# A change to a kernel

A Trainium2 kernel in raw Bass. Each change is traced through the code before it is run; then its result is given, and at the end why.

## The inputs

From the reference program:

~~~python
D_MODEL = 1024
BATCH = 1
SEQ = 128
DEPTH = 2
DEC_BATCH = 1
DEC_SEQ = 512
PAST_LEN = 128
GRID_W = 64
EPS = 1e-6
N_MOD = 6
SSD_HEADDIM = 64
SSD_HEADS = D_MODEL // SSD_HEADDIM
SSD_INNER = SSD_HEADS * SSD_HEADDIM
SSD_GROUPS = 2
SSD_STATE = 128
SSD_CONV_W = 3
SSD_CHUNK = 128
SSD_XBC = SSD_INNER + 2 * SSD_GROUPS * SSD_STATE
SC_WIDTH = D_MODEL
SC_CONV_W = 3
MIX0_IN = SSD_INNER + SSD_XBC + 2 * SSD_HEADS + 3 * SC_WIDTH
MIX0_OUT = SSD_INNER + SC_WIDTH
NA_HEAD_DIM = 64
NA_HEADS = D_MODEL // NA_HEAD_DIM
NA_INNER = NA_HEADS * NA_HEAD_DIM
NA_KH = 8
NA_KW = 16
Q_BLOCK = 128
D_FF = ((8 * D_MODEL // 3 + 255) // 256) * 256
FFN_CONV_W = 3
N_SSD_LAYERS = (DEPTH + 1) // 2
N_NA_LAYERS = DEPTH // 2
kernel_name = 'hybrid_ssd_conv_natten_prefix_dit_step'
~~~

The reference program's inputs, by name, type and shape:

~~~text
x_prompt: float32 [1, 128, 1024]
x_sample: float32 [1, 512, 1024]
state_ssd: float32 [1, 1, 2, 16, 64, 128]
cache_k: float32 [1, 1, 128, 16, 64]
cache_v: float32 [1, 1, 128, 16, 64]
c: float32 [1, 1024]
c_ctx: float32 [1024]
ada_w: float32 [2, 1024, 6144]
ada_b: float32 [2, 6144]
norm_mix_g: float32 [2, 1024]
norm_ffn_g: float32 [2, 1024]
ssd_w_in: float32 [1, 1024, 5664]
ssd_conv_w: float32 [1, 3, 1536]
ssd_conv_b: float32 [1, 1536]
ssd_dt_bias: float32 [1, 2, 16]
ssd_a_log: float32 [1, 2, 16]
ssd_d: float32 [1, 2, 16]
ssd_norm_g: float32 [1, 1024]
sc_conv_w: float32 [1, 3, 1024]
mix0_w_out: float32 [1, 2048, 1024]
na_w_qkv: float32 [1, 1024, 3072]
na_rpb: float32 [1, 16, 15, 31]
na_w_out: float32 [1, 1024, 1024]
ffn_w_gate: float32 [2, 1024, 2816]
ffn_w_up: float32 [2, 1024, 2816]
ffn_conv_w: float32 [2, 3, 2816]
ffn_w_down: float32 [2, 2816, 1024]
final_norm_g: float32 [1024]
~~~

## The kernel

This version passes the check below. Parts that the changes do not touch are left out, as marked.

~~~python
from contextlib import ExitStack, contextmanager
import concourse.bass as bass
from concourse import mybir
F32 = mybir.dt.float32
F32R = mybir.dt.float32r
I32 = mybir.dt.int32
ALU = mybir.AluOpType
ACT = mybir.ActivationFunctionType
P = 128
D = 1024
C = D // P
NCTX, NLAT = 128, 512
PAD = 4
LAT0 = NCTX + PAD
T = LAT0 + NLAT
# ... lines 16 to 19 left out
LC = NLAT // P
NC = LC + 1
EPS = 1e-6
GRID_W = 64
ROWS = NLAT // GRID_W
# ... lines 25 to 28 left out
BIG = 1e30
# ... lines 30 to 34 left out
KINDS = 5
K_DA, K_SUM, K_DT, K_END, K_DEC = range(KINDS)
RAW, RING = 2, 4
MODS = 6
# ... lines 39 to 44 stand in the diff
SECS = DEPTH * MODS
ADA_N = 512
IN_SLOTS = 12
MIX_SLOTS = 4 * C
OUT_SLOTS = 2 * C
QKV_SLOTS = 3 * C
# ... lines 51 to 54 left out
FFN_SLOTS = 2 * FC + 2 * 2 * C
SLOT_FFN = [SLOT_OUT + OUT_SLOTS, SLOT_OUT + OUT_SLOTS + FFN_SLOTS + QKV_SLOTS + NA_SLOTS]
SLOT_QKV = SLOT_FFN[0] + FFN_SLOTS
SLOT_NA = SLOT_QKV + QKV_SLOTS
# ... lines 59 to 61 left out
FFN_TILES = 2 * FC + 2 * C
TILE_FFN = [TILE_OUT + C, TILE_OUT + C + FFN_TILES + QKV_SLOTS + C]
TILE_QKV = TILE_FFN[0] + FFN_TILES
TILE_NA = TILE_QKV + QKV_SLOTS
# ... lines 66 to 73 left out
BTYPE = [0, 1, 1, 2]
# ... lines 75 to 94 left out
def trunk(nc, x_prompt, x_sample, state_ssd, cache_k, cache_v, c, c_ctx, ada_w, ada_b, norm_mix_g, norm_ffn_g,
# ... lines 96 to 98 left out
    x_dram = nc.dram_tensor("x_spill", [P, C * T], F32, kind="Internal").ap()
    tab_dram = nc.dram_tensor("bias_table", [HEADS, DR * TABW], F32, kind="Internal").ap()
    with ExitStack() as ctx:
        def sb(name, shape, dt=F32):
            return ctx.enter_context(nc.sbuf_tensor(name, shape, dt))
        def sem(name):
            return ctx.enter_context(nc.semaphore(name))
# ... lines 106 to 114 left out
        ident = sb("ident", [P, P])
# ... lines 116 to 132 left out
        root_t, rinv_t = roots[:, 0], roots[:, 1]
# ... lines 134 to 186 left out
        mbuf = mix("mbuf", [P, 5, NLAT])
        cs = mix("cs", [P, 4, NLAT])
# ... lines 189 to 213 left out
        TQ = NLAT + NCTX
        kt = at("kt", 0, [P, C * TQ])
        qt = at("qt", C * TQ * 4, [P, C * TQ])
        vwin = at("vwin", 2 * C * TQ * 4, [P, 8 * P])
        spread_sums = at("spread_sums", 2 * C * TQ * 4, [P, TQ])
        kct = at("kct", 2 * C * TQ * 4 + 2 * TQ * 4, [P, C * P])
        na_at = [X0]
        def na(name, shape, dt=F32):
            n = 4
            for s in shape[1:]:
                n *= s
            t = at(name, na_at[0], shape, dt)
            na_at[0] += (n + 31) // 32 * 32
            return t
        bias = na("bias", [P, 2, 3, 384])
        vs = na("vs", [P, TQ])
        ao = vs
        sums = na("sums", [P, 2 * C * NC])
        nmax = na("nmax", [P, 2, 2])
        rsum = na("rsum", [P, 2, NC, 2])
        win = na("win", [P, 2, ROWS, 48])
        vtok = na("vtok", [P, 8, D])
        vc = na("vc", [P, D])
        kc = na("kc", [P, D])
        sp_ = na("sp", [P, 2, 2, 384])
        ptb = na("ptb", [P, 2, 2, 384])
        outs = nc.alloc_sbuf_tensor_at("outs", [P, NC, D], F32, offset=outs_at)
        gx = at("gx", N0 + 2 * ROW, [P, 2, T])
        ps = ctx.enter_context(nc.psum_tensor("ps", [P, 8, 512], F32))
        S = {n: sem(n) for n in (
            "raw_loaded0 raw_loaded1 high_split low_split slot_used tile_free0 tile_free1 params_loaded "
            "tokens_loaded table_loaded table_stored consts_ready table_ready dskip_loaded par_transposed "
            "par_ready first_loaded0 first_loaded1 first_loaded2 first_loaded3 first_loaded4 first_loaded5 "
# ... lines 247 to 253 stand in the diff
            "conv_tanh scale_ready act_free ffn_mid ffn_up ffn_conv ffn_gelu ffn_ready ffn_high yb_ready q_ready keys_ready keys_turned keys_out v_windowed v_transposed v_taken "
            "caches_loaded kc_transposed kc_ready attn_copied scores_ready scores_taken probs_ready pt_ready "
            "pt_copied_act pt_copied_dve o_ready sums_inverted sums_spread sums_copied lat_scaled ctx_scaled o_high o_low win_loaded0 win_loaded1 bias_ready "
            "gx_ready gx_turned out_copied token_sums token_roots out_scaled stored k_stored dve act pool").split()}
# ... lines 258 to 264 left out
        BLOCKS = C * NC
        ON_ACT = [True for n in range(BLOCKS)]
# ... lines 267 to 270 left out
        block = ctx.enter_context(nc.Block())
# ... lines 272 to 279 left out
        def _(sp):
# ... lines 281 to 311 left out
            sp.dma_start(x_dram, x[:]).then_inc(S["x_spilled"], 16)
# ... lines 313 to 333 left out
            sp.wait_ge(S["x_spilled"], 16)
            sp.wait_ge(S["act_ready"], C)
# ... lines 336 to 379 left out
            for s in range(4):
                weights(SLOT_QKV, 0, s, rows(w_qkv, 0, C, QKV[0] + s * P))
            for s in range(2):
                sp.wait_ge(S[f"tile_free{s}"], TILE_QKV // 2)
            sp.dma_start(x_dram, x[:]).then_inc(S["x_spilled"], 16)
# ... lines 385 to 390 left out
            def qkv_weights(part, i):
                for s in range(4):
                    weights(SLOT_QKV + part * C, i, s, rows(w_qkv, 0, C, QKV[part] + (4 * i + s) * P))
            qkv_weights(0, 1)
            sp.wait_ge(S["act_ready"], 4 * C)
            sp.wait_ge(S["squares_summed"], 4)
            sp.wait_ge(S["x_spilled"], 32)
            sp.wait_ge(S["table_stored"], 16)
            sp.dma_start(kc[:], cache_k[0, 0].rearrange("s h d -> s (h d)")).then_inc(S["caches_loaded"], 16)
            sp.dma_start(vc[:], cache_v[0, 0].rearrange("s h d -> s (h d)")).then_inc(S["caches_loaded"], 16)
# ... lines 401 to 406 left out
            for s in range(4):
                weights(SLOT_NA, 0, s, rows(w_no, 0, C, s * P))
            with sp.Fori(0, C - 1) as i:
                for hh in range(2):
# ... lines 411 to 419 stand in the diff
            for q, n in enumerate(OUT_DVE):
                sp.wait_ge(S["out_scaled"], q + 1)
                dst = y_sample[0, n * P:n * P + P, :] if n < LC else y_prompt[0]
                sp.dma_start(dst, outs[:, n, :]).then_inc(S["stored"], 16)
        @block.gpsimd
        def _(pool):
            st = Steps(pool, S["pool"])
            g = nc.gpsimd
            st.did(g.memset(ident[:], 0.0))
# ... lines 429 to 434 left out
            g.affine_select(out=ident[:], in_=ident[:], compare_op=ALU.not_equal, fill=1.0, base=0, pattern=[[-1, P]], channel_multiplier=1)
# ... lines 436 to 441 left out
            def low(b, i, s):
                pool.wait_ge(S["high_split"], b + s + 1 + 4 * i)
                g.tensor_tensor(w_lo[:, s], raw[:, s % RAW], w_hi[:, s], ALU.subtract).then_inc(S["low_split"], 1)
            for s in range(RAW):
                low(SLOT_IN, 0, s)
            for s in range(RAW, 4):
                low(SLOT_IN, 0, s)
            with pool.Fori(0, SLOT_FFN[0] // 4) as i:
                for s in range(4):
                    low(SLOT_IN + 4, i, s)
            with pool.Fori(0, (SLOT_QKV - SLOT_FFN[0]) // 4) as i:
                for s in range(4):
                    low(SLOT_FFN[0] + 4, i, s)
            with pool.Fori(0, (SLOT_NA - SLOT_QKV) // 4 - 1) as i:
# ... lines 456 to 465 stand in the diff
                        pool.wait_ge(S["scores_taken"], 2 * (NC * (i - 1) + LC - 1) + hh + 1)
                    for t in range(3):
                        dst = bias[:, hh, t, 0:256].rearrange("p (k r c) -> p k r c", k=2, r=ROWS)
                        w = win[:, hh, :, TSTART[t]:TSTART[t] + SPAN].rearrange("p r (k c) -> p k r c", k=2)
# ... lines 470 to 475 stand in the diff
            with pool.Fori(0, (ALL_SLOTS - SLOT_FFN[1]) // 4 - 1) as i:
                for s in range(4):
                    low(SLOT_FFN[1] + 4, i, s)
# ... lines 479 to 481 left out
        def _(pe):
# ... lines 483 to 506 left out
            def whole_tile(b, i, s, tb, per, k, norm=None, frees=False, between=None, before=None):
                slot_ready(b, i, s)
                tile_free(tb, per, i, k)
                if norm is not None:
                    before = ("act_ready", C * norm + 1)
                if between is None:
                    mm = half_slot(k % 2, s, range(C), act_hi, act_lo, True, True, before=before, frees=frees)
                else:
                    half_slot(k % 2, s, range(C // 2), act_hi, act_lo, True, False, before=before)
                    between()
                    mm = half_slot(k % 2, s, range(C // 2, C), act_hi, act_lo, False, True, before=before)
                mm.then_inc(S["slot_used"], 1)
            def norm_stats(n):
                bank = 7
# ... lines 521 to 523 left out
                token_sums(bank, P).then_inc(S["squares_summed"], 1)
            def token_sums(bank, off):
                for n in range(NC):
                    c0 = LAT0 + n * P if n < LC else 0
                    mm = t.matmul(ps[:, bank, off + 2 * n:off + 2 * n + 2], acc[:, c0:c0 + P], ones[:, 0:2], start=True, stop=True)
                return mm
# ... lines 530 to 539 stand in the diff
                    whole_tile(b, 0, s, tb, 4, s, norm=n if s == 0 else None, between=(lambda: norm_spread(n)) if s == 1 else None)
                    if s == 0:
                        norm_stats(n)
                    if after is not None:
                        after(s)
            def ada_step(bank, step, q):
                pe.wait_ge(S["ada_loaded"], 16 * step + 16)
                for k in range(2):
                    for b in range(2):
                        g = ADA_COLS * (2 * k + b)
                        mm = t.matmul(ps[g:g + ADA_COLS, bank, :], csil_w[:, 2 * q + k, :], ada[:, k, b * ADA_N:b * ADA_N + ADA_N],
                                      start=(q == 0), stop=(q == ADA_STEPS - 1))
                mm.then_inc(S["ada_used"], 1)
            def ada_columns(bank, col):
                for n in range(ADA_N // P):
                    mm = t.matmul(ps[:, bank, col + 4 * n:col + 4 * n + 4], arow[:, n * P:n * P + P], sel[:], start=True, stop=True)
# ... lines 556 to 558 left out
            for n, r in enumerate((112, 120, 3 * FC, 3 * FC)):
                mm = t.transpose(ps[:, 4, n * P:n * P + r], prow[0:r, n, :], ident[0:r, 0:r])
# ... lines 561 to 563 left out
            for s in range(C):
                if s >= 2:
                    pe.wait_ge(S["x_copied"], s - 1)
                for n in range(LC):
                    t.transpose(ps[:, 5 + s % 2, n * P:n * P + P], tok[:, n, s * P:s * P + P], ident[:])
                t.transpose(ps[:, s % 2, 0:P], tok[:, LC, s * P:s * P + P], ident[:]).then_inc(S["x_transposed"], 1)
# ... lines 570 to 578 left out
            picks = ident[:].rearrange("p (b q) -> p b q", b=4)[:, :, 0:2]
# ... lines 580 to 582 left out
            pe.wait_ge(S["wdt_ready"], 1)
            pe.wait_ge(S["mod_ready"], 1)
            for k in range(C):
                pe.wait_ge(S["act_ready"], k + 1)
# ... lines 587 to 591 left out
                if k == C - 1:
                    mm.then_inc(S["dt_summed"], 1)
# ... lines 594 to 601 left out
            mm.then_inc(S["dt_summed"], 1)
            for s in range(1, 4):
                whole_tile(SLOT_IN, 0, s, 0, 4, s)
            pe.wait_ge(S["sc_ready"], 1)
# ... lines 606 to 610 left out
            mm.then_inc(S["sums_ready"], 1)
            def group_scores(g):
                for n in range(NC):
                    c0 = LAT0 + n * P if n < LC else 0
                    bank, off = (5, n * P) if n < LC else (7, 0)
                    t.matmul(ps[:, bank, off:off + P], bc[:, g, c0:c0 + P], bc[:, 2 + g, c0:c0 + P], start=True, stop=True)
                    bank = 6 if n < LC else 4
                    mm = t.transpose(ps[:, bank, off:off + P], bc[:, g, c0:c0 + P], ident[:])
                mm.then_inc(S["group_summed"], 1)
            for s in range(4):
                whole_tile(SLOT_IN + 4, 0, s, 4, 4, s)
            pe.wait_ge(S["sc_ready"], 2)
            pe.wait_ge(S["sums_exp"], 1)
            pe.wait_ge(S["xin_ready"], 4)
            for n in range(LC):
                bank, off = 4 + 3 * (n // 2), P + n % 2 * P
# ... lines 627 to 635 left out
            def mixer_pair(j0, i, more=True):
# ... lines 637 to 665 left out
                t.transpose(ps[:, 4, 2 * P:3 * P], h0[:, 1, :], ident[:]).then_inc(S["ctok_ready"], 1)
# ... lines 667 to 746 left out
            def ffn(lay):
                b, tb, ready = SLOT_FFN[lay], TILE_FFN[lay], lay * FC
                for f0, nf in FPARTS:
                    if f0 == 0:
                        first_tiles((2, 4)[lay], b, tb)
                    with pe.Fori(1 if f0 == 0 else 0, nf // 2) as i:
                        for s in range(4):
                            whole_tile(b, i, s, tb, 4, s)
                    b, tb, ready = b + 2 * nf, tb + 2 * nf, ready + nf
                    def down_tile(i, m, between=None):
                        k = m % 2
                        for q in range(2):
# ... lines 759 to 761 left out
                            elif between is not None:
                                between()
# ... lines 764 to 770 left out
                    else:
                        down_tile(0, 0)
                        with pe.Fori(0, C // 2 - 1) as i:
                            for m in (1, 2):
                                down_tile(i, m, between=lambda: turn_out(i, m - 1))
                        down_tile(C // 2 - 1, 1, between=lambda: turn_out(C // 2 - 1, 0))
                        turn_out(C // 2 - 1, 1)
                    b, tb = b + 2 * C, tb + C
            def turn_out(i, k):
# ... lines 780 to 782 left out
                for n in range(LC):
                    t.transpose(ps[:, 4 + k, n * P:n * P + P], gx[:, k, LAT0 + n * P:LAT0 + n * P + P], ident[:])
                t.transpose(ps[:, 6 + k, 0:P], gx[:, k, 0:NCTX], ident[:]).then_inc(S["gx_turned"], 1)
            ffn(0)
            def v_windows(i, s):
                pe.wait_ge(S["v_windowed"], 4 * i + s + 1)
                pe.wait_ge(S["v_taken"], 4 * i + s + 1)
                bank = 4 + 2 * (s % 2)
                for w in range(8):
                    mm = t.transpose(ps[:, bank + w // 4, (w % 4) * P:(w % 4) * P + P], vwin[:, w * P:w * P + P], ident[:])
                mm.then_inc(S["v_transposed"], 1)
            first_tiles(3, SLOT_QKV, TILE_QKV, after=lambda s: v_windows(0, s - 1) if s > 0 else None)
# ... lines 795 to 816 stand in the diff
                    pe.wait_ge(S[f"tile_free{n}"], TILE_NA // 2)
                if n > 0:
                    pe.wait_ge(S["scores_taken"], 2 * n - 1)
                if b == 0:
                    pe.wait_ge(S["q_ready"], i + 1)
                if n == 0:
                    pe.wait_ge(S["kc_ready"], 1)
                if b < LC:
                    for h in range(2):
                        hp = slice(64 * h, 64 * h + 64)
                        src = kt[hp, i * TQ + WIN[b]:i * TQ + WIN[b] + NLAT - GRID_W + SPAN]
                        grid = bass.AP(tensor=src.tensor, offset=src.offset, ap=[src.ap[0], [QW, 2], [GRID_W, ROWS], [1, QW]])
                        t.matmul(ps[:, (2 * n + h) % 3, 0:256], qt[hp, i * TQ + b * P:i * TQ + b * P + P], grid, start=True, stop=True)
                for h in range(2):
                    hp = slice(64 * h, 64 * h + 64)
# ... lines 832 to 837 stand in the diff
                    if n >= 1:
                        sem_, count = copied(n - 1, h)
                        pe.wait_ge(S[sem_], count)
                    for k in range(3) if n % NC < LC else [2]:
                        mm = t.transpose(ps[:, 3 + h, k * P:k * P + P], sp_[:, n % 2, h, k * P:k * P + P], ident[:])
                    mm.then_inc(S["pt_ready"], 1)
            def values(n):
# ... lines 845 to 850 left out
                if b == LC and i == 0:
                    pe.wait_ge(S["keys_out"], 1)
                if b == LC and i >= 1:
                    pe.wait_ge(S["ctx_scaled"], i)
                for k in range(3) if b < LC else [2]:
                    for h in range(2):
                        cols = slice(i * P + 64 * h, i * P + 64 * h + 64)
                        lhs = vtok[:, 7, cols] if b == LC else vc[:, cols] if k == 2 else vtok[:, WIN[b] // 8 + 2 * k, cols]
# ... lines 859 to 861 left out
            def spread_rows(i, ctx):
                pe.wait_ge(S["sums_inverted"], 2 * i + ctx + 1)
                if ctx:
# ... lines 865 to 867 left out
                else:
                    blocks = range(LC)
                    if i >= 1:
                        pe.wait_ge(S["sums_copied"], 2 * i - 1)
# ... lines 872 to 883 stand in the diff
                if n >= NC and n % NC < 2:
                    spread_rows(n // NC - 1, n % NC)
                if 1 <= n < BLOCKS + 1:
                    turn(n - 1)
            for part in range(2):
                for s in range(4):
                    whole_tile(SLOT_NA + 4 * part, 0, s, TILE_NA + 4 * part, 4, s, frees=4 * part + s == C - 1,
                               before=("o_low", 1) if part == 0 and s == 0 else None)
# ... lines 892 to 896 left out
        def _(act):
            a = nc.scalar.activation
            st = Steps(act, S["act"])
            def split(b, i, s):
                act.wait_ge(S[f"raw_loaded{s % RAW}"], slot16(b, i, s))
                if not (isinstance(i, int) and b + s + 4 * i < RING):
                    act.wait_ge(S["slot_used"], b + s - RING + 1 + 4 * i)
                a(w_hi[:, s], raw[:, s % RAW], ACT.Copy).then_inc(S["high_split"], 1)
# ... lines 905 to 912 left out
            def root(n):
                bank = 3 if n == 0 else 7
                a(eps[:, 1:2], eps[:, 0:1], ACT.Sqrt)
                act.wait_ge(S["squares_summed"], n + 1)
                a(root_t.rearrange("p n q -> p (n q)"), ps[:, bank, P:P + 2 * NC], ACT.Sqrt, scale=1.0 / D, bias=eps[:, 0:1]
                  ).then_inc(S["roots_ready"], 1)
            def inverse(n):
                bank = 2 if n == 0 else 6
                dst = spread if n in DEFERRED else rinv
                act.wait_ge(S["rinv_spread"], 2 * n + 1)
                a(dst[:, 0:NCTX], ps[:, bank + 1, 0:P], ACT.Copy)
                act.wait_ge(S["rinv_spread"], 2 * n + 2)
                a(dst[:, LAT0:T], ps[:, bank, :], ACT.Copy).then_inc(S["rinv_ready"], 1)
# ... lines 926 to 937 left out
            def copy_row(bank, steps, squared):
                act.wait_ge(S["ada_used"], steps)
                act.wait_ge(S["squares_used"], squared)
                a(arow[:], ps[:, bank, :], ACT.Copy).then_inc(S["row_copied"], 1)
            act.dma_start(tok[:, 0:LC, :], x_sample[0].rearrange("(c p) d -> p c d", p=P)).then_inc(S["tokens_loaded"], 16)
            act.dma_start(tok[:, LC, :], x_prompt[0]).then_inc(S["tokens_loaded"], 16)
            act.dma_start(wdt[:], w_in.rearrange("(k p) n -> p k n", p=P)[:, :, U_DT:U_DT + 2 * HEADS]
                          ).then_inc(S["wdt_loaded"], 16)
# ... lines 946 to 961 left out
            a(root_t[:, :, 0:1], root_t[:, :, 0:1], ACT.Sqrt, scale=1.0 / D, bias=eps[:, 0:1]).then_inc(S["roots_ready"], 1)
            act.wait_ge(S["wdt_loaded"], 16)
# ... lines 964 to 969 left out
            def first_piece(dst, c, lo, hi, stream):
                return a(dst, xn[:, c * T + lo:c * T + hi], ACT.Identity, scale=scale_a[:, c, stream:stream + 1],
                         bias=mod[:, 0, c, stream:stream + 1])
            for c in range(C):
# ... lines 974 to 979 left out
                if c % 2 == 0:
                    if c > 0:
                        act.wait_ge(S["act_ready"], c)
# ... lines 983 to 998 left out
            act.wait_ge(S["dt_summed"], 1)
# ... lines 1000 to 1004 left out
            act.wait_ge(S["sums_ready"], 1)
            act.wait_ge(S["sc_ready"], 2)
# ... lines 1007 to 1056 left out
            act.dma_start(x[:], x_dram).then_inc(S["x_reloaded"], 16)
# ... lines 1058 to 1064 left out
            def only_splits(b, count):
                with act.Fori(0, count) as i:
                    for s in range(4):
                        split(b + 4, i, s)
# ... lines 1069 to 1089 left out
            def out_turn(i, pair):
# ... lines 1091 to 1095 left out
                for k in range(2):
# ... lines 1097 to 1108 left out
                    if late:
                        split(b, 2 * i, 2 + k)
# ... lines 1111 to 1113 left out
            def ffn(lay):
                b, tb = SLOT_FFN[lay], TILE_FFN[lay]
                f = lay * FC
                for f0, nf in FPARTS:
                    with act.Fori(0, nf // 2) as i:
                        for k in range(2):
# ... lines 1120 to 1123 left out
                            split(b + 4, i, 2 * k)
                            act.wait_ge(S["ffn_conv"], n)
                            for stream, (lo, hi) in enumerate(HALVES):
                                ins = a(fe[k][:, lo:hi], ft[k][:, lo:hi], ACT.Gelu_apprx_tanh, bias=gb[:, k, stream:stream + 1])
# ... lines 1128 to 1130 left out
                            split(b + 4, i, 2 * k + 1)
                    b += 2 * nf
                    tb += 2 * nf
                    if f0 == 0:
                        only_splits(b, C // 2)
# ... lines 1136 to 1141 left out
            act.sem_inc(S["v_taken"], 2)
            def v_taken(i, s):
                act.wait_ge(S["v_transposed"], 4 * i + s + 1)
                for h in range(2):
                    ins = a(vtok[:, 4 * h:4 * h + 4, bass.ds((4 * i + s) * P, P)],
                            ps[:, 4 + 2 * (s % 2) + h, :].rearrange("p (w n) -> p w n", w=4), ACT.Copy)
                ins.then_inc(S["v_taken"], 1)
            with act.Fori(0, 2) as i:
                for s in range(4):
                    split(SLOT_QKV + 4, i, s)
# ... lines 1152 to 1163 stand in the diff
                    if n >= 2:
                        act.wait_ge(S["o_ready"], n - 1)
                    c0 = 0 if n % NC < LC else 256
                    a(ptb[:, n % 2, 1, c0:384], ps[:, 4, c0:384], ACT.Copy).then_inc(S["pt_copied_act"], 1)
            def spread_copy(i, ctx):
                act.wait_ge(S["sums_spread"], 2 * i + ctx + 1)
                if i >= 1:
                    act.wait_ge(S["ctx_scaled" if ctx else "lat_scaled"], i)
                dst, src = (spread_sums[:, NLAT:TQ], ps[:, 7, P:2 * P]) if ctx else (spread_sums[:, 0:NLAT], ps[:, 6, :])
                a(dst, src, ACT.Copy).then_inc(S["sums_copied"], 1)
            def outputs_high(i):
                act.wait_ge(S["ctx_scaled"], i + 1)
                a(act_hi[:, i * T + LAT0:i * T + T].rearrange("p (r b c) -> p b r c", r=ROWS, b=QB),
                  ao[:, 0:NLAT].rearrange("p (b r c) -> p b r c", b=QB, r=ROWS), ACT.Copy)
# ... lines 1178 to 1184 stand in the diff
                    turned_copy(n - 1)
                if i >= 0 and b < 2:
# ... lines 1187 to 1196 stand in the diff
                    if m < C - 1:
                        split(SLOT_NA + 4 * part + 4, 0, s)
                    else:
# ... lines 1200 to 1206 left out
                    if m == C - 1:
                        split(SLOT_NA + 4 * part + 4, 0, s)
# ... lines 1209 to 1212 left out
            a(root_t.rearrange("p n q -> p (n q)"), ps[:, 0, 0:2 * NC], ACT.Sqrt, scale=1.0 / D, bias=eps[:, 0:1]
              ).then_inc(S["token_roots"], 1)
            act.wait_ge(S["token_roots"], 2)
            for n in OUT_ACT:
                st.then_wait(a(outs[:, n, :], outs[:, n, :], ACT.Copy, scale=rinv_t[:, n, 0:1]))
# ... lines 1218 to 1220 left out
        def _(dve):
# ... lines 1222 to 1226 left out
            def bcast(ap, axis, shape):
                return ap.unsqueeze(axis).broadcast_to(shape)
# ... lines 1229 to 1240 left out
            st.then_wait(stt(csil[:], csth[:].rearrange("p s k -> p k s"), 1.0,
                             par[:, R_C:R_C + 2 * C].rearrange("p (s k) -> p k s", s=2), ALU.add, ALU.mult))
# ... lines 1243 to 1247 left out
            def add_squares(n, c0):
# ... lines 1249 to 1251 left out
                tt(acc[:], acc[:], sq[:], ALU.add).then_inc(S["squares_used"], 1)
            for c0 in range(C):
# ... lines 1254 to 1256 left out
                if c0 == LC:
                    dve.wait_ge(S["roots_ready"], 1)
                    v.reciprocal(rinv_t[:, :, 0:1], root_t[:, :, 0:1]).then_inc(S["token_inverse"], 1)
# ... lines 1260 to 1262 left out
            tt(wdt_lo[:], wdt[:], wdt_hi[:], ALU.subtract).then_inc(S["wdt_ready"], 1)
# ... lines 1264 to 1280 left out
            for n, last_col in enumerate((31.0, 31.0, 23.0)):
                st.then_wait(ts(dist, kcf, qf[:, 1 + n:2 + n], -1.0, ALU.add, ALU.mult))
                st.then_wait(ts(dist, dist, last_col, None, ALU.add))
# ... lines 1284 to 1287 left out
            def inverse(n):
# ... lines 1289 to 1293 left out
                v.reciprocal(rinv_t, root_t).then_inc(S["token_inverse"], 1)
# ... lines 1295 to 1307 left out
            for c in range(C):
                if c % 2 == 0:
                    if c > 0:
                        dve.wait_ge(S["act_ready"], c - 1)
# ... lines 1312 to 1318 left out
                tt(act_lo[:, c * T:c * T + T], nt[:, c % 2], act_hi[:, c * T:c * T + T], ALU.subtract).then_inc(S["act_ready"], 1)
# ... lines 1320 to 1327 left out
            def deferred_start(n):
                shift, sec, gain = DEFERRED[n]
                stt(scale_a[:], mod[:, sec], 1.0, bcast(par[:, gain:gain + C], 2, [P, C, 2]), ALU.add, ALU.mult).then_inc(S["scale_ready"], 1)
# ... lines 1331 to 1333 left out
            def deferred_low(n, c):
# ... lines 1335 to 1342 left out
                ins.then_inc(S["act_ready"], 1)
# ... lines 1344 to 1355 left out
            def norm(n, src, dst_hi, dst_lo, shift=None, gain=None):
                def low(c0, s):
                    dve.wait_ge(S["act_high"], C * n + 1 + c0)
                    if shift is None:
                        cols = bass.ds(c0 * T, T)
                        ins = tt(dst_lo[:, cols], nt[:, s], dst_hi[:, cols], ALU.subtract)
                    else:
                        for lo, hi, stream in STREAMS:
                            cols = bass.ds(c0 * T + lo, hi - lo)
                            bias = mod[:].rearrange("p m c s -> p (m c s)")[:, bass.ds((shift * C + c0) * 2 + stream, 1)]
                            ins = stt(dst_lo[:, cols], nt[:, s, lo:hi], bias, dst_hi[:, cols], ALU.add, ALU.subtract)
                    ins.then_inc(S["act_ready"], 1)
# ... lines 1368 to 1370 left out
                with dve.Fori(0, (last - 1) // 2) as i:
                    norm_times(src, 2 * i + 1, 1, gain)
                    low(2 * i, 0)
                    dve.wait_ge(S["act_ready"], C * n + 2 * i + 1)
                    norm_times(src, 2 * i + 2, 0, gain)
                    low(2 * i + 1, 1)
                    dve.wait_ge(S["act_ready"], C * n + 2 * i + 2)
# ... lines 1378 to 1383 left out
                for q in range(C - OWN):
                    dve.wait_ge(S["act_high"], C * n + OWN + q + 1)
                    cols = slice((OWN + q) * T, (OWN + q + 1) * T)
                    tt(dst_lo[:, cols], nx[:, q], dst_hi[:, cols], ALU.subtract).then_inc(S["act_ready"], 1)
# ... lines 1388 to 1396 left out
            dve.wait_ge(S["dt_summed"], 2)
            st.then_wait(tt(grid(xx), ps[:, 5, 0:NC * 32].rearrange("p (c n) -> p c n", c=NC), bcast(dtb[:, 0, :], 1, [P, NC, 32]), ALU.add))
# ... lines 1399 to 1402 left out
            st.then_wait(ts(zz, ee, 2.0, None, ALU.add))
            st.then_wait(v.reciprocal(zz, zz))
# ... lines 1405 to 1407 left out
            for n in (15, 13, 11, 9, 7, 5, 3):
                st.then_wait(stt(pp, pp, 1.0 / n, qq, ALU.add, ALU.mult))
            st.then_wait(stt(pp, pp, 1.0, zz, ALU.add, ALU.mult))
            st.then_wait(stt(sc[:, :, K_DT, :], grid(pp), 2.0, grid(mm_), ALU.mult, ALU.add))
            dve.wait_ge(S["a_exp"], 1)
            stt(sc[:, :, K_DA, :], sc[:, :, K_DT, :], -1.0, bcast(dtb[:, 1, :], 1, [P, NC, 32]), ALU.mult, ALU.mult
                ).then_inc(S["sc_ready"], 1)
            st.did(v.memset(gpad[:, 0:1], 0.0))
            st.then_wait(v.memset(gpad[:, T + 1:T + 2], 0.0))
            def conv(w, w0, w2, n_cols, buf, dst):
                st.then_wait(stt(dst[:], buf[:, 0:T], w[:, bass.ds(w0, 1)], dst[:], ALU.mult, ALU.add))
                return stt(dst[:], buf[:, 2:T + 2], w[:, bass.ds(w2, 1)], dst[:], ALU.mult, ALU.add)
            def conv_in(tile, i, s, ci, n, dst):
# ... lines 1421 to 1423 left out
                stt(dst, zs[:], 1.0, cgs[:], ALU.add, ALU.mult).then_inc(S["xin_ready"], 1)
            for s in range(4):
                conv_in(s, 0, s, C + s, s, bc[:, s, :])
            dve.wait_ge(S["sums_ready"], 1)
            sums_ps = ps[:, 6, 0:NC * 96].rearrange("p (n q) -> p n q", n=NC)
            v.tensor_copy(sc[:, :, K_SUM, :], sums_ps[:, :, 0:32]).then_inc(S["sc_ready"], 1)
# ... lines 1430 to 1432 left out
            def group_taken(g):
                dve.wait_ge(S["group_summed"], g + 1)
# ... lines 1435 to 1441 left out
            for i in range(2):
                if i == 1:
                    dve.wait_ge(S["x_spilled"], 16)
# ... lines 1445 to 1454 left out
            def modulation(m0, cols):
                adab = par[:, bass.ds(R_ADAB + m0, C)].rearrange("p (b n) -> p b n", b=2).unsqueeze(3).broadcast_to([P, 2, C // 2, 2])
                dst = mod[:].rearrange("p m c s -> p (m c) s")[:, bass.ds(m0, C), :].rearrange("p (b n) s -> p b n s", b=2)
                tt(dst, cols.rearrange("p (n b s) -> p b n s", n=C // 2, b=2), adab, ALU.add).then_inc(S["mod_ready"], 1)
            for g in range(GROUPS):
# ... lines 1460 to 1472 left out
                def pair_of_heads(i, more=True):
# ... lines 1474 to 1525 left out
                    stt(F(zs[:]), F(zs[:]), 1.0, V(0), ALU.add, ALU.mult).then_inc(S["tile_free0"], 1)
# ... lines 1527 to 1550 left out
                    st.then_wait(stt(lat, lat, skip, ps[:, 6, :], ALU.mult, ALU.add))
# ... lines 1552 to 1554 left out
                    st.then_wait(stt(ctx_, ctx_, skip, ps[:, 4, 2 * P:3 * P], ALU.mult, ALU.add))
# ... lines 1556 to 1587 left out
            dve.wait_ge(S["x_reloaded"], 16)
# ... lines 1589 to 1604 left out
            def ffn(lay):
                b, tb, f = SLOT_FFN[lay], TILE_FFN[lay], lay * FC
                st.then_wait(tt(wsum[:], par[:, R_FW[lay]:R_FW[lay] + FC], par[:, R_FW[lay] + FC:R_FW[lay] + 2 * FC], ALU.add))
# ... lines 1608 to 1666 left out
            def take(k, dst, off, lat, pieces):
                v.tensor_copy(wb[:, k, :], ps[:, 2 * k, NCTX:LAT0:PAD - 1])
                for bank, lo, hi, col0, at_ in pieces:
                    src, by = ps[:, 2 * k + bank, lo:hi], spread[:, col0:col0 + hi - lo]
                    if lat and bank + lo > 0:
                        src, by = ps[:, 2 * k + bank, hi - 1::-1][:, 0:hi - lo], spread[:, col0 + hi - lo - 1:col0 - 1:-1]
                    ins = tt(dst[:, bass.ds(off + at_, hi - lo)], src, by, ALU.mult)
                ins.then_inc(S[f"tile_free{k}"], 1)
            REVERSED = [(1, 0, HALF, HALF, 0), (0, LAT0, HALF, LAT0, HALF), (0, 0, NCTX, 0, NLAT)]
            FORWARD = [(0, LAT0, HALF, LAT0, 0), (1, 0, HALF, HALF, NB0), (0, 0, NCTX, 0, NLAT)]
            dve.wait_ge(S["x_spilled"], 32)
            dve.wait_ge(S["rinv_ready"], 4)
            with dve.Fori(0, 2) as i:
                for s in range(4):
                    k = s % 2
                    used(SLOT_QKV, i, s)
                    take(k, vs, 0, True, REVERSED)
                    dve.wait_ge(S[f"tile_free{k}"], (TILE_QKV + s) // 2 + 1 + 2 * i)
                    dve.wait_ge(S["v_taken"], 4 * i + s + 2)
                    flat = vs[:, 0:NLAT]
                    windows = bass.AP(tensor=flat.tensor, offset=flat.offset, ap=[flat.ap[0], [8, 7], [GRID_W, ROWS], [1, QW]])
                    ts(vwin[:, 0:7 * P].rearrange("p (w r c) -> p w r c", w=7, r=ROWS), windows, wb[:, k, 1:2], None, ALU.add)
                    ts(vwin[:, 7 * P:8 * P], vs[:, NLAT:TQ], wb[:, k, 0:1], None, ALU.add).then_inc(S["v_windowed"], 1)
                    dve.wait_ge(S["v_windowed"], 4 * i + s + 1)
            with dve.Fori(0, 2) as i:
                for s in range(4):
                    k, off = s % 2, (4 * i + s) * TQ
                    used(SLOT_QKV + C, i, s)
                    take(k, kt, off, True, REVERSED)
                    dve.wait_ge(S[f"tile_free{k}"], (TILE_QKV + C + s) // 2 + 1 + 2 * i)
                    for lo, hi, stream in ((0, NLAT, 1), (NLAT, TQ, 0)):
                        cols = bass.ds(off + lo, hi - lo)
                        ins = ts(kt[:, cols], kt[:, cols], wb[:, k, stream:stream + 1], None, ALU.add)
                    ins.then_inc(S["keys_ready"], 1)
# ... lines 1701 to 1708 stand in the diff
                q0 = m * TQ
                ts(qt[:, q0:q0 + NLAT].rearrange("p (b r c) -> p b r c", b=QB, r=ROWS), vs[:, 0:NLAT].rearrange("p (r b c) -> p b r c", r=ROWS, b=QB),
                   wb[:, k, 1:2], HD ** -0.5, ALU.add, ALU.mult)
                ts(qt[:, q0 + NLAT:q0 + TQ], vs[:, NLAT:TQ], wb[:, k, 0:1], HD ** -0.5, ALU.add, ALU.mult).then_inc(S["q_ready"], 1)
                dve.wait_ge(S["q_ready"], m + 1)
# ... lines 1714 to 1730 stand in the diff
                        continue
                    dve.wait_ge(S["pt_ready"], 2 * n + h + 1)
                    if n >= 2:
                        dve.wait_ge(S["o_ready"], n - 1)
                    c0 = 0 if n % NC < LC else 256
                    v.tensor_copy(ptb[:, n % 2, h, c0:384], ps[:, 3 + h, c0:384]).then_inc(S["pt_copied_dve"], 1)
            def inverted(i, ctx):
                dve.wait_ge(S["probs_ready"], 2 * NC * i + 2 * (NC if ctx else LC))
                if i >= 2:
                    dve.wait_ge(S["sums_spread"], 2 * (i - 2) + ctx + 1)
                u0, u1 = (2 * LC, 2 * NC) if ctx else (0, 2 * LC)
                v.reciprocal(rsum[:, i % 2].rearrange("p b h -> p (b h)")[:, u0:u1], sums[:, 2 * NC * i + u0:2 * NC * i + u1]
                             ).then_inc(S["sums_inverted"], 1)
            def scaled_out(i, ctx):
                dve.wait_ge(S["sums_copied"], 2 * i + ctx + 1)
                dve.wait_ge(S["o_ready"], NC * i + LC + ctx)
                if i >= 1:
                    dve.wait_ge(S["o_high"], i)
                    dve.wait_ge(S["o_low"], i)
                if ctx:
                    tt(ao[:, NLAT:TQ], ps[:, 7, 0:P], spread_sums[:, NLAT:TQ], ALU.mult).then_inc(S["ctx_scaled"], 1)
                else:
                    tt(ao[:, 0:NLAT], ps[:, 5, :], spread_sums[:, 0:NLAT], ALU.mult).then_inc(S["lat_scaled"], 1)
            def outputs_low(i):
                dve.wait_ge(S["o_high"], i + 1)
                lat, cx = slice(i * T + LAT0, i * T + T), slice(i * T, i * T + NCTX)
                tt(act_lo[:, lat].rearrange("p (r b c) -> p b r c", r=ROWS, b=QB), ao[:, 0:NLAT].rearrange("p (b r c) -> p b r c", b=QB, r=ROWS),
                   act_hi[:, lat].rearrange("p (r b c) -> p b r c", r=ROWS, b=QB), ALU.subtract)
# ... lines 1759 to 1765 stand in the diff
                    scaled_out(i, b - 1)
                if 1 <= n <= BLOCKS:
                    turned_copy(n - 1)
                if n < BLOCKS and b == LC:
                    inverted(n // NC, 0)
                if i >= 0 and b == 0:
# ... lines 1772 to 1782 stand in the diff
                        deferred_low(4, c0)
            deferred_low(4, C - 1)
            add_squares(4, C - 1)
# ... lines 1786 to 1788 left out
            v.reciprocal(rinv_t, root_t).then_inc(S["token_roots"], 1)
            dve.wait_ge(S["token_roots"], 2)
            for n in OUT_DVE:
                ts(outs[:, n, :], outs[:, n, :], rinv_t[:, n, 0:1], None, ALU.mult).then_inc(S["out_scaled"], 1)
# ... lines 1793 to 1795 left out
_OUTS = [(1, NCTX, D), (1, NLAT, D), (1, 1, 2, HEADS, HD, NS), (1, 1, NCTX, HEADS, HD), (1, 1, NCTX, HEADS, HD)]
# ... lines 1797 to 1811 left out
~~~

## The check

Each version is built for the chip and then run in the instruction-level simulator with its race detector on. The run must end, and the outputs must be finite and agree with the reference within bounds. A version can fail by a data race, a semaphore race, a deadlock, NaN or inf, wrong values, a read of memory that it has not written, or a refusal by the build. The simulator fills memory that was never written with NaN and refuses most reads of bytes that still belong to an earlier tile.

## Change 1, to the kernel above

~~~diff
--- before.py
+++ after.py
@@ -39,6 +39,7 @@
 DEPTH = 2
 OUT_ACT, OUT_DVE = (0, 2), (1, 3, 4)
 OWN = 3
+EARLY = 3
 UNITS = 2 * NC
 ADA_STEPS = C // 2
 ADA_COLS = 32
@@ -247,7 +248,7 @@
             "first_loaded6 first_loaded7 dtrow_ready ya_ready csil_ready x_transposed x_scaled x_copied ada_loaded "
             "ada_used row_copied mod_turned first_summed first_copied first_turned nt_ready dskip_ready mod_ready "
             "squares_ready squares_used squares_summed roots_ready token_inverse rinv_spread scaled_ready rinv_ready pool_scaled act_high "
-            "act_ready x_spilled x_reloaded wdt_loaded wdt_ready dt_summed sc_ready sums_ready group_summed "
+            "act_ready x_spilled x_early x_reloaded wdt_loaded wdt_ready dt_summed sc_ready sums_ready group_summed "
             "group_ready prep_ready xtok_ready xtok_taken ctok_ready ctok_taken rows_ready rows_exp seg_ready "
             "seg_exp m_ready hf_ready hf_taken hb_ready hb_taken y_ready cstate_ready cstate_taken cstate_stored "
             "h0_loaded gate_tanh csil_tanh sums_exp dt_exp a_exp wdt_high yb_high xin_ready conv_scaled conv_ready "
@@ -411,9 +412,11 @@
                     windows = windows_of(2 * i + 2 + hh)
                     sp.wait_ge(S["bias_ready"], 2 * i + hh + 1)
                     window_load(hh, windows)
+            sp.wait_ge(S["scores_taken"], 2 * BLOCKS)
+            sp.dma_start(x[:, 0:EARLY * T], x_dram[:, 0:EARLY * T]).then_inc(S["x_early"], 16)
             sp.wait_ge(S["o_low"], C)
             sp.wait_ge(S["k_stored"], 32)
-            sp.dma_start(x[:], x_dram).then_inc(S["x_reloaded"], 16)
+            sp.dma_start(x[:, EARLY * T:C * T], x_dram[:, EARLY * T:C * T]).then_inc(S["x_reloaded"], 16)
             for s in range(4):
                 weights(SLOT_NA + 4, 0, s, rows(w_no, 0, C, (4 + s) * P))
             ffn_loads(1)
@@ -456,10 +459,8 @@
                 for s in range(4):
                     low(SLOT_QKV + 4, i, s)
             pool.wait_ge(S["x_spilled"], 32)
-            for s in range(4):
-                low(SLOT_NA, 0, s)
             pool.wait_ge(S["attn_copied"], 1)
-            for i in range(C):
+            def bias_tables(i):
                 for hh in range(2):
                     pool.wait_ge(S[f"win_loaded{hh}"], 128 * i + 128)
                     if i > 0:
@@ -470,6 +471,11 @@
                         m = masks[:, t, :].rearrange("p (k c) -> p k c", k=2).unsqueeze(2).broadcast_to([P, 2, ROWS, QW])
                         last = g.tensor_tensor(dst, w, m, ALU.add)
                     last.then_inc(S["bias_ready"], 1)
+            bias_tables(0)
+            for s in range(4):
+                low(SLOT_NA, 0, s)
+            for i in range(1, C):
+                bias_tables(i)
             with pool.Fori(0, NA_SLOTS // 4) as i:
                 for s in range(4):
                     low(SLOT_NA + 4, i, s)
@@ -530,10 +536,9 @@
             def norm_spread(n):
                 bank = 2 if n == 0 else 6
                 pe.wait_ge(S["token_inverse"], n + 1)
-                t.matmul(ps[:, bank + 1, 0:P], rinv_t[:, LC, 0:1].broadcast_to([P, P]), ident[:], start=True, stop=True
-                         ).then_inc(S["rinv_spread"], 1)
+                t.transpose(ps[:, bank + 1, 0:P], rinv_t[:, LC, 0:1].broadcast_to([P, P]), ident[:]).then_inc(S["rinv_spread"], 1)
                 for q in range(LC):
-                    mm = t.matmul(ps[:, bank, q * P:q * P + P], rinv_t[:, q, 0:1].broadcast_to([P, P]), ident[:], start=True, stop=True)
+                    mm = t.transpose(ps[:, bank, q * P:q * P + P], rinv_t[:, q, 0:1].broadcast_to([P, P]), ident[:])
                 mm.then_inc(S["rinv_spread"], 1)
             def first_tiles(n, b, tb, after=None):
                 for s in range(4):
@@ -795,22 +800,6 @@
             for s in range(4):
                 whole_tile(SLOT_QKV, 1, s, TILE_QKV, 4, s)
                 v_windows((3 + s) // 4, (3 + s) % 4)
-            for part, i in ((1, 0), (1, 1), (2, 0), (2, 1)):
-                for s in range(4):
-                    whole_tile(SLOT_QKV + part * C, i, s, TILE_QKV + part * C, 4, s)
-                    if (part, i, s) == (1, 0, 0):
-                        v_windows(1, 3)
-                    if (part, i, s) == (1, 0, 1):
-                        pe.wait_ge(S["caches_loaded"], 32)
-                        pe.wait_ge(S["v_taken"], 2 + C)
-                        for n in range(C):
-                            mm = t.transpose(ps[:, 4 + n // 4, (n % 4) * P:(n % 4) * P + P], kc[:, n * P:n * P + P], ident[:])
-                        mm.then_inc(S["kc_transposed"], 1)
-                    if (part, i, s) == (2, 0, 1):
-                        pe.wait_ge(S["keys_ready"], C)
-                        for n in range(C):
-                            mm = t.transpose(ps[:, 6 + n // 4, (n % 4) * P:(n % 4) * P + P], kt[:, n * TQ + NLAT:n * TQ + TQ], ident[:])
-                        mm.then_inc(S["keys_turned"], 1)
             def scores(n):
                 i, b = n // NC, n % NC
                 if n < 2:
@@ -832,6 +821,23 @@
                     keys = kct[hp, i * P:i * P + P] if b < LC else kt[hp, i * TQ + NLAT:i * TQ + TQ]
                     mm = t.matmul(ps[:, (2 * n + h) % 3, 256:384], qt[hp, i * TQ + b * P:i * TQ + b * P + P], keys, start=True, stop=True)
                 mm.then_inc(S["scores_ready"], 1)
+            for part, i in ((1, 0), (1, 1), (2, 0), (2, 1)):
+                for s in range(4):
+                    whole_tile(SLOT_QKV + part * C, i, s, TILE_QKV + part * C, 4, s,
+                               between=(lambda: scores(0)) if (part, i, s) == (2, 1, 3) else None)
+                    if (part, i, s) == (1, 0, 0):
+                        v_windows(1, 3)
+                    if (part, i, s) == (1, 0, 1):
+                        pe.wait_ge(S["caches_loaded"], 32)
+                        pe.wait_ge(S["v_taken"], 2 + C)
+                        for n in range(C):
+                            mm = t.transpose(ps[:, 4 + n // 4, (n % 4) * P:(n % 4) * P + P], kc[:, n * P:n * P + P], ident[:])
+                        mm.then_inc(S["kc_transposed"], 1)
+                    if (part, i, s) == (2, 0, 1):
+                        pe.wait_ge(S["keys_ready"], C)
+                        for n in range(C):
+                            mm = t.transpose(ps[:, 6 + n // 4, (n % 4) * P:(n % 4) * P + P], kt[:, n * TQ + NLAT:n * TQ + TQ], ident[:])
+                        mm.then_inc(S["keys_turned"], 1)
             def turn(n):
                 for h in range(2):
                     pe.wait_ge(S["probs_ready"], 2 * n + h + 1)
@@ -872,12 +878,11 @@
                     else:
                         pe.wait_ge(S["keys_out"], 1)
                 for b in blocks:
-                    for h in range(2):
-                        out = ps[64 * h:64 * h + 64, 7 if ctx else 6, P if ctx else b * P:2 * P if ctx else b * P + P]
-                        mm = t.matmul(out, rsum[:, i % 2, b, h:h + 1].broadcast_to([P, 64]), ident[:], start=True, stop=True)
+                    out = ps[:, 7, P:2 * P] if ctx else ps[:, 6, b * P:b * P + P]
+                    mm = t.transpose(out, rsum[:, i % 2, b, :].unsqueeze(2).broadcast_to([P, 2, 64]), ident[:])
                 mm.then_inc(S["sums_spread"], 1)
             for n in range(BLOCKS + 3):
-                if n < BLOCKS:
+                if 0 < n < BLOCKS:
                     scores(n)
                 if 2 <= n < BLOCKS + 2:
                     values(n - 2)
@@ -1152,12 +1157,21 @@
                     v_taken(i, s)
             act.wait_ge(S["kc_transposed"], 1)
             a(kct[:].rearrange("p (b n) -> p b n", b=2), ps[:, 4:6, :], ACT.Copy).then_inc(S["kc_ready"], 1)
-            only_splits(SLOT_QKV + C, 4)
+            act.wait_ge(S["v_taken"], 2 + C)
+            act.dma_start(new_v[0, 0].rearrange("s h d -> s (h d)"), vtok[:, 7, :]).then_inc(S["k_stored"], 16)
+            only_splits(SLOT_QKV + C, 3)
+            act.wait_ge(S["keys_out"], 1)
+            act.dma_start(new_k[0, 0].rearrange("s h d -> s (h d)"), kc[:]).then_inc(S["k_stored"], 16)
             def probs(n, h):
                 act.wait_ge(S["scores_taken"], 2 * n + h + 1)
                 c0 = 0 if n % NC < LC else 256
                 a(sp_[:, n % 2, h, c0:384], sp_[:, n % 2, h, c0:384], ACT.Exp, scale=-1.0, bias=nmax[:, n % 2, h:h + 1],
                   accum_out=sums[:, 2 * n + h:2 * n + h + 1]).then_inc(S["probs_ready"], 1)
+            for s in range(3):
+                split(SLOT_NA, 0, s)
+            probs(0, 0)
+            probs(0, 1)
+            split(SLOT_NA, 0, 3)
             def turned_copy(n):
                 if ON_ACT[n]:
                     act.wait_ge(S["pt_ready"], 2 * n + 2)
@@ -1178,7 +1192,7 @@
                 a(act_hi[:, i * T:i * T + NCTX], ao[:, NLAT:TQ], ACT.Copy).then_inc(S["o_high"], 1)
             for n in range(BLOCKS + NC):
                 i, b = n // NC - 1, n % NC
-                if n < BLOCKS:
+                if 0 < n < BLOCKS:
                     probs(n, 0)
                     probs(n, 1)
                 if 1 <= n <= BLOCKS:
@@ -1187,10 +1201,6 @@
                     spread_copy(i, b)
                 if i >= 0 and b == 3:
                     outputs_high(i)
-            act.dma_start(new_v[0, 0].rearrange("s h d -> s (h d)"), vtok[:, 7, :]).then_inc(S["k_stored"], 16)
-            act.wait_ge(S["keys_out"], 1)
-            act.dma_start(new_k[0, 0].rearrange("s h d -> s (h d)"), kc[:]).then_inc(S["k_stored"], 16)
-            act.wait_ge(S["k_stored"], 32)
             for part in range(2):
                 for s in range(4):
                     m = 4 * part + s
@@ -1701,8 +1711,22 @@
             dve.wait_ge(S["x_spilled"], 32)
             v.memset(bias[:].rearrange("p h t n -> p (h t) n")[:, :, 256:384], 0.0).then_inc(S["attn_copied"], 1)
             st.then_wait(v.memset(sums[:], 0.0))
+            def scored(n, h):
+                if n % NC == 0:
+                    dve.wait_ge(S["bias_ready"], 2 * (n // NC) + h + 1)
+                if h == 0:
+                    dve.wait_ge(S["scores_ready"], n + 1)
+                if n >= 2:
+                    dve.wait_ge(S["pt_ready"], 2 * (n - 2) + h + 1)
+                c0 = 0 if n % NC < LC else 256
+                bt = BTYPE[n % NC] if n % NC < LC else 0
+                v.tensor_tensor_reduce(sp_[:, n % 2, h, c0:384], ps[:, (2 * n + h) % 3, c0:384], bias[:, h, bt, c0:384], -1.0, BIG,
+                                       ALU.add, ALU.min, nmax[:, n % 2, h:h + 1]).then_inc(S["scores_taken"], 1)
             for m in range(C):
                 k = m % 2
+                if m == C - 1:
+                    scored(0, 0)
+                    scored(0, 1)
                 dve.wait_ge(S["slot_used"], SLOT_QKV + 2 * C + m + 1)
                 take(k, vs, 0, False, FORWARD)
                 dve.wait_ge(S[f"tile_free{k}"], (TILE_QKV + 2 * C + m) // 2 + 1)
@@ -1714,17 +1738,6 @@
                 if m == 2:
                     dve.wait_ge(S["keys_turned"], 1)
                     v.tensor_copy(kc[:].rearrange("p (b n) -> p b n", b=2), ps[:, 6:8, :]).then_inc(S["keys_out"], 1)
-            def scored(n, h):
-                if n % NC == 0:
-                    dve.wait_ge(S["bias_ready"], 2 * (n // NC) + h + 1)
-                if h == 0:
-                    dve.wait_ge(S["scores_ready"], n + 1)
-                if n >= 2:
-                    dve.wait_ge(S["pt_ready"], 2 * (n - 2) + h + 1)
-                c0 = 0 if n % NC < LC else 256
-                bt = BTYPE[n % NC] if n % NC < LC else 0
-                v.tensor_tensor_reduce(sp_[:, n % 2, h, c0:384], ps[:, (2 * n + h) % 3, c0:384], bias[:, h, bt, c0:384], -1.0, BIG,
-                                       ALU.add, ALU.min, nmax[:, n % 2, h:h + 1]).then_inc(S["scores_taken"], 1)
             def turned_copy(n):
                 for h in range(2):
                     if h == 1 and ON_ACT[n]:
@@ -1759,7 +1772,7 @@
                 tt(act_lo[:, cx], ao[:, NLAT:TQ], act_hi[:, cx], ALU.subtract).then_inc(S["o_low"], 1)
             for n in range(BLOCKS + NC):
                 i, b = n // NC - 1, n % NC
-                if n < BLOCKS:
+                if 0 < n < BLOCKS:
                     scored(n, 0)
                     scored(n, 1)
                 if i >= 0 and 1 <= b < 3:
@@ -1772,11 +1785,12 @@
                     inverted(i, 1)
                 if i >= 0 and b == 4:
                     outputs_low(i)
-            dve.wait_ge(S["x_reloaded"], 32)
-            dve.wait_ge(S["k_stored"], 32)
+            dve.wait_ge(S["x_early"], 16)
             new_sum()
             deferred_start(4)
             for m in range(C):
+                if m == EARLY:
+                    dve.wait_ge(S["x_reloaded"], 32)
                 residual(SLOT_NA + m + 1, m % 2, m, MODS + 2, 4 if m < C - 1 else None)
                 if m == C - 2:
                     for c0 in range(C - 1):
~~~

### Trace

1. Hunks in order.
- `EARLY = 3`; new semaphore `x_early`.
- SP: the x reload is cut into columns 0:3T after `scores_taken` 80, and 3T:8T after `o_low` and `k_stored`.
- Pool: `bias_tables(0)` goes ahead of the four `low(SLOT_NA, ...)`.
- PE: `norm_spread` (banks 2/3 or 6/7) uses transposes. `scores` is defined earlier, and `scores(0)` runs inside tile (2,1,3). `spread_rows` (banks 6, 7) uses one 128-row transpose per block. The loop skips n = 0.
- ACT: the `new_v`/`new_k` stores move up, `only_splits` drops from 4 to 3, NA splits surround `probs(0, *)`, and the wait on `k_stored` goes.
- DVE: `scored` is defined earlier and runs for n = 0 before m = 7. `x_early` replaces the up-front `x_reloaded`, and the wait on `k_stored` goes.

2. Does `scores(0)` overwrite a live bank? Tile (2,1,3) has k = 1, and `take` reads it from `2 * k + bank`, so banks 2 and 3. `scores(0)` writes (0+h)%3, banks 0 and 1. It waits for `tile_free0 >= TILE_NA // 2`. The q tile m = 6 raises tile_free0 to (TILE_NA-2)//2+1 = TILE_NA//2, exactly when DVE has taken banks 0 and 1. The zero region of a starting matmul is its own bank, so the open sums in banks 2 and 3 keep their bits.

3. Are its operands ready? `kt`: PE has already waited for `keys_ready` C at (2,0,1). `kct`: `kc_ready` 1. `qt` head pair 0: `q_ready` 1. All of these are met before tile (2,1,3).

4. Is there a cycle at the n = 0 head? DVE after m = 6 waits for `bias_ready` 1 and `scores_ready` 1. PE needs slot NA-1 split and its low part, then the m = 6 take, then `scores(0)`. ACT's three loops split QKV+12 through QKV+23 = NA-1. Pool's five loops cover the lows up to NA-1. None of them needs DVE's m = 7.

5. ACT then splits NA+0, NA+1, NA+2. The last waits for `slot_used` NA-1, meaning tiles through index NA-2, which precede `scores(0)`. `probs(0, *)` waits for `scores_taken` 1 and 2. Only afterwards does NA+3 wait for `slot_used` NA, which the second half of (2,1,3) gives. The sequence has no loop, and the total of splits matches the old four iterations.

6. Raw ring: NA+2 reuses raw[0], so SP presumably needs the low of NA+0, which Pool now does after `bias_tables(0)`. That table needs `win_loaded` 128 and `attn_copied` 1. The SP loop loads windows 2 and up, each after a `bias_ready`, so windows 0 and 1 must be loaded before it. Lines 401 to 406, ahead of the NA weights, are left out. `attn_copied` comes from DVE before its q loop and needs no NA slot. Nothing printed closes a cycle. `bias_tables(1)` waits for `scores_taken` 7 and 8, and Pool does NA's four lows before it.

7. n = 1: `scores(1)` uses banks 2 and 0 and waits for tile_free1 TILE_NA//2 (the m = 7 take) and `scores_taken` 1 (bank 0 read). `turn(0)` writes banks 3 and 4 after that, so bank 3 of the tile is free. In a middle trip, n = 17, banks 34%3 = 1 and 2 follow `scores_taken` 33 as before. At n = 39 the last `scores_taken` is 80. The loops on DVE and ACT skip n = 0 only, so each count still has one increment per block and half.

8. Do the early x columns hit a live buffer? 3·644·4 = 7728 bytes. From X0, `bias` takes 2·3·384·4 = 9216 bytes. With x starting at X0, as the name says, the early load lies wholly in `bias`. Its last reader is `scored(39, 1)`, whose increment makes 80. Pool's writes reach SP through `bias_ready`, DVE and `scores_taken`. The race closes on `sp.wait_ge(S["scores_taken"], 2 * BLOCKS)`.

9. The remaining x bytes, 7728 to 20608, cover the rest of `bias`, `vs`, `sums`, `nmax`, `rsum`, `win` (to 15296) and the first rows of `vtok`. `o_low` 8 follows `o_ready`, `sums_copied` and `o_high` of the last pair, so all readers are done. `vtok` slot 7 starts at 15296+28672, outside x.

10. Semaphores: `x_reloaded` is still 16+16, and DVE waits for 32 at m == 3, before `residual` touches columns from 3T. `x_early` has one DMA and one wait for 16. `k_stored` gets both stores, and SP waits only for 32, the full sum of both.

11. The early stores: `vtok[:, 7]` is complete at `v_taken` 2+8 = 10, and ACT waits for it. `kc` is written by DVE at m = 2 under `keys_out`, also waited for. PE's reads of `kc` precede `keys_turned`. ACT reaches the `keys_out` wait after splitting NA-1, long after tile (2,0,2), so DVE's m = 2 needs nothing held back.

12. Removed waits on `k_stored`: can a later write hit `kc` (X0+52160) or `vtok` slot 7 while a store reads it? SP still waits for 32 before the second reload, so DVE from m = 3 is ordered. For `new_sum`/`deferred_start` and the `residual` of m = 0, DVE is not ordered behind the stores. The x columns written are outside those bytes. The places of `acc`, `sq` and the residual scratch are left out, as are ACT's lines 1200 to 1206. No printed write lands there; it remains a risk.

13. `scored(0)` writes `sp_` and `nmax` while q tile 7 is pending. `sp_` follows `kc`, which is already in use in that phase. `take` reads `spread` and writes `vs`. The address of `spread` is not printed; that it lies clear of `sp_` and `nmax` is likely. `sums` is cleared before the loop, so `probs(0)` writes it after the clear.

14. Transposes: `out = in.T @ identity`. With in[n, m] = rinv[n], out[m, n] = rinv[n], as the matmul gave. For `spread_rows`, the input column 64h+j is rsum[:, h], so out[64h+j, n] = rsum[n, h], equal to the two old halves. The Trainium skill's PSUM page says a transpose writes the input dtype uncast, and both sides are fp32. The input is [P, 2, 64] with steps 1 and 0 against a flat [P, 128] output; 128 columns match 128 rows. Whether the builder's transpose takes a three-dimensional input is not shown. Bank 7 columns 0:P hold finished context sums, not an open group, and cleared bits leave data.

15. Weighing: no fault is established. The riskiest new access is the early x load over `bias`, closed by the wait for `scores_taken` 80. Remaining doubts are the three-dimensional transpose input and hidden scratch beneath the stores' source bytes. A pass is the forecast.

Verdict before the run: it passes the check (chance of passing: 75 in 100).

### Result

The version was refused by the build.

~~~text
AssertionError: matmul: the stationary operand (lhsT) lowers to [[20, 128], [1, 2], [0, 64]], which must be a [K, M] pattern with exactly one free dimension (got 3 dims including the partition dim); slice or rearrange lhsT so its free dims merge (the compiler back end: "RHS AP can only have one free dimension")
  line 1823, in kernel: trunk(nc, *args)
  line 487, in trunk: @block.tensor
  line 890, in _: spread_rows(n // NC - 1, n % NC)
  line 882, in spread_rows: mm = t.transpose(out, rsum[:, i % 2, b, :].unsqueeze(2).broadcast_to([P, 2, 64]), ident[:])
~~~

## Trying a fix

The build refuses the transpose in `spread_rows`, whose input becomes the stationary operand. `rsum` is [P, 2, NC, 2] with NC = 5, so its partition step is 20. `rsum[:, i % 2, b, :].unsqueeze(2).broadcast_to([P, 2, 64])` gives [20, 128], [1, 2], [0, 64]. Steps 1 and 0 cannot merge, which leaves two free dimensions where one is allowed. The change caused this by joining the two heads; step 14 left the point open. A repair needs one free dimension per instruction: one head, repeated 64 times, into its own 64 output partitions. Two transposes per block supply that and need no new buffer, unlike a materialised copy of both heads. The inputs in `norm_spread` are [P, 1] broadcast to [P, P], one free dimension, and stay.

~~~diff
--- before.py
+++ after.py
@@ -879,6 +879,7 @@
                         pe.wait_ge(S["keys_out"], 1)
                 for b in blocks:
-                    out = ps[:, 7, P:2 * P] if ctx else ps[:, 6, b * P:b * P + P]
-                    mm = t.transpose(out, rsum[:, i % 2, b, :].unsqueeze(2).broadcast_to([P, 2, 64]), ident[:])
+                    for h in range(2):
+                        out = ps[64 * h:64 * h + 64, 7 if ctx else 6, P if ctx else b * P:2 * P if ctx else b * P + P]
+                        mm = t.transpose(out, rsum[:, i % 2, b, h:h + 1].broadcast_to([P, 64]), ident[:])
                 mm.then_inc(S["sums_spread"], 1)
             for n in range(BLOCKS + 3):
~~~

Each input now lowers to one free dimension of step 0 and count 64, and each output has 64 partitions by 128 columns, as the old matmuls had. The increment stays on the last transpose, so `sums_spread` keeps its counts. The new risk is a transpose that starts at output partition 64. The refusal also hid every run-time question, above all the early stores against unprinted scratch and the early x load. The trace found those closed or unlikely, so a pass is favoured. Chance of passing: 77 in 100.

The patched version was refused by the build.

~~~text
DOES NOT COMPILE: (Matmult: I-6158)Source Kernel "kernel:"File "kernel.py",line 883 [INTERNAL_ERROR] [NCC_IBIR151] PSUM partition on transpose matrix multiplication outputs must be 0, got partition 64 instead!
[cut]
~~~

### A second try, on top of the first

The run shows that the first fault is gone, but the patch fell short: its output broke another rule. The compiler requires a transpose to write from PSUM partition 0 and got partition 64. For h = 1, `out = ps[64 * h:64 * h + 64, ...]` starts there, and the patched `t.transpose` writes it. One transpose of both heads needs two free dimensions, which the first message refuses; one per head needs partition 64, which this one refuses. Only an expanded copy of `rsum` would allow a transpose, at the price of a buffer and new ordering. An ordinary matmul against `ident` may start at 64, as in the version that passed, and gives out[64h + j, n] = rsum[n, h]. The transpose here is therefore the faulty line. Those in `norm_spread` write all 128 partitions from 0 and stay.

~~~diff
--- before.py
+++ after.py
@@ -881,5 +881,5 @@
                     for h in range(2):
                         out = ps[64 * h:64 * h + 64, 7 if ctx else 6, P if ctx else b * P:2 * P if ctx else b * P + P]
-                        mm = t.transpose(out, rsum[:, i % 2, b, h:h + 1].broadcast_to([P, 64]), ident[:])
+                        mm = t.matmul(out, rsum[:, i % 2, b, h:h + 1].broadcast_to([P, 64]), ident[:], start=True, stop=True)
                 mm.then_inc(S["sums_spread"], 1)
             for n in range(BLOCKS + 3):
~~~

The inner lines of `spread_rows` are now those of the passing kernel, so neither refusal can come from them. `sums_spread` still rises once per call, and every value lands on the same partitions. The transposes of `norm_spread` have one free dimension and start at partition 0. What remains is the change's new ordering: early stores, the split x reload and scratch in unprinted lines, none of it simulated yet. A pass is likely, not certain. Chance of passing: 82 in 100.

The patched version passed the check.

The passing run confirms that the build accepts per-head matmuls and that the simulator reports no fault in the new schedule; the patched version was not run on a chip. The patch cures the fault for the check and gives up the single transpose per block in `spread_rows`. "Only an expanded copy of `rsum` would allow a transpose" is false: head 0's output starts at partition 0. "Closed or unlikely" overstates step 12, which left "a risk".

## Why change 1 failed

Two build rules decide the case. The first message says that the stationary operand may have only one free dimension, and a transpose's data input is that operand. The second says that a transpose's PSUM output must start at partition 0, a rule that the messages do not place on an ordinary matmul.

Before the change, `spread_rows` met the first by handling one head at a time. It never came under the second, because each half was a matmul. Joining the heads broke the first rule; splitting them again while keeping the transpose broke the second for head 1.

On a chip. The build refuses this version, so no program exists and nothing reaches a chip.

The trace in hindsight. Step 14 went wrong. It argued that the values were equal, wrote the input as "[P, 2, 64] with steps 1 and 0", and then left "Whether the builder's transpose takes a three-dimensional input is not shown" as a doubt under a pass.

Matching 128 elements to 128 rows was taken as enough. The removed lines were the clue: they issued one matmul per `h`, with a single broadcast dimension. The several-dimensional `grid` in `scores` is a moving operand and gives no licence for a stationary one. The first try then kept the transpose and leaned on the shape that "the old matmuls had", though it named the start at output partition 64 as the new risk; equal shape did not make the two equally legal.

The recounts in steps 2, 4, 5, 7, 8 and 9 hold: `TILE_NA // 2`, the 12 QKV splits, `scores_taken` 80, 7728 and 9216 bytes, 15296 for `vtok`. The patched version keeps the change's schedule, so its pass bears out the order of steps 4 to 7 for this check. It also leaves out DVE's own wait on `k_stored`, although DVE's wait for `x_reloaded` 32 still stands behind SP's wait on it, and no race was reported at `kc` or `vtok`: the risk of step 12 did not show in this run, though the lines that place the scratch remain unprinted.

To carry over. When two TensorE instructions are fused by widening the stationary operand or the data input of a transpose, write out its [step, count] pairs and check that all free pairs merge into one. A broadcast of step 0 inside an axis of step 1 does not merge, even when the element count and values are right. When a matmul is turned into a transpose, check too that its PSUM output starts at partition 0.
